# A change to a kernel

A Trainium2 kernel in raw Bass. Each change is traced through the code before it is run; then its result is given, and at the end why.

## The inputs

From the reference program:

~~~python
D_MODEL = 1024
BATCH = 1
SEQ = 512
DEPTH = 2
CHUNK = 64
Q_BLOCK = 128
A_HEADS = 8
A_HEAD_DIM = 64
A_WIDTH = A_HEADS * A_HEAD_DIM
IDX_HEADS = 8
IDX_DIM = 64
TOPK_MAX = 256
B_HEADS = 8
B_Q_LORA = 384
B_KV_LORA = 256
B_NOPE = 64
B_ROPE = 32
B_QK = B_NOPE + B_ROPE
B_V = 64
B_WIDTH = B_HEADS * B_V
ROPE_BASE = 10000.0
REL_BUCKETS = 32
REL_MAX_DIST = 128
D_FF = 2816
CONV_W = 3
EPS = 1e-6
IN_SIZES = (A_WIDTH, A_WIDTH, A_WIDTH,
            IDX_HEADS * IDX_DIM, IDX_DIM, IDX_HEADS,
            B_Q_LORA, B_KV_LORA, B_ROPE,
            D_MODEL, D_MODEL)
IN_COLS = 3 * A_WIDTH + IDX_HEADS * IDX_DIM + IDX_DIM + IDX_HEADS + B_Q_LORA + B_KV_LORA + B_ROPE + 2 * D_MODEL
DEPTH_2 = 1
HEAD_DIM = 64
DIL_PATTERNS = ((128, 1), (512, 4), (2048, 16))
DIL_BLOCK = 128
B_KV_HEADS = 2
B_GROUP = B_HEADS // B_KV_HEADS
CMP_LEN = 32
CMP_STRIDE = 16
CMP_HIDDEN = 128
SEL_BLOCK = 64
SEL_TOPN = 16
SEL_Q_CHUNK = 64
CMP_OVERLAP = (1.0, 2.0, 2.0, 2.0, 1.0)
WIN_LEN = 512
def setup_inputs(seed=0):
    out = dict(first_inputs(seed))
    for name, value in second_inputs(seed + 1).items():
        if name != "x":
            out[name + "_2"] = value
    return out
def setup_inputs(seed=0):
    import zlib
    import numpy as np
    out = dict(_drawn_inputs(seed))
    spreads = {}
    factors = {'rel_bias': 4.186,
     'norm_mix': 2.941,
     'a_q_norm': 8.0,
     'a_k_norm': 8.0,
     'b_cq_norm': 8.0,
     'b_ckv_norm': 8.0,
     'b_q_norm': 8.0,
     'b_k_norm': 8.0,
     'b_gate': 8.0,
     'conv_b': 4.359,
     'norm1_g_2': 8.0,
     'rel_bias_2': 5.532,
     'cmp_k_b1_2': 23.528,
     'cmp_v_b1_2': 64.0,
     'norm2_g_2': 4.819,
     'norm_f_g_2': 7.439}
    for name, (base, spread) in spreads.items():
        noise = np.random.default_rng([zlib.crc32(name.encode()), seed]).standard_normal(out[name].shape)
        drawn = base * np.exp(spread * noise) if base else spread * noise
        out[name] = jnp.asarray(drawn.astype(out[name].dtype))
    for name, factor in factors.items():
        out[name] = (out[name] * factor).astype(out[name].dtype)
    return out
~~~

## The kernel

This version passes the check below. Parts that the changes do not touch are left out, as marked.

~~~python
from contextlib import ExitStack
import numpy as np
import concourse.bass as bass
from concourse import mybir
F32 = mybir.dt.float32
F32R = mybir.dt.float32r
ALU = mybir.AluOpType
ACT = mybir.ActivationFunctionType
P = 128
S = 512
D = 1024
DC = D // P
LAYERS = 2
HEADS = 8
# ... lines 15 to 29 left out
WT = 8
# ... lines 31 to 34 left out
WIN = 2 * P * 2 + P
PC_MIX = 0
# ... lines 37 to 77 left out
BESIDE_INDEX = [("cq", 0), ("cq", 1), ("cq", 2), ("ckv", 0), ("ckv", 1), ("qa", 0), ("qa", 1), ("qa", 2), ("qa", 3)]
INDEX_COUNT = (4, 4, 2, 2, 2, 2, 2, 3, 3)
SQUARES = [("cq", k) for k in range(QLC)] + [("ckv", k) for k in range(KVLC)]
SQUARES += [("qa", c) for c in range(4)] + [("kr", 0)] + [("qn", c) for c in range(4)] + [("qr", r) for r in range(2)]
SQUARES += [("kn", c) for c in range(4)] + [("ka", c) for c in range(4)]
SQUARE_AT = {k: n for n, k in enumerate(SQUARES)}
SQUARE_SLOTS = 4
WIDTHS = dict(cq=QL, ckv=KVL, qa=HD, ka=HD, kr=QK, qn=QK, qr=QK, kn=QK)
ROW_NORMS = ("lat", "b", "qk")
ROW_STAT = dict(lat=1, qk=0, b=1)
SPREADS_B = [(k, c) for c in range(4) for k in ("qn", "kn", "qr", "kr") if c < 2 or k[1] == "n"]
SPREADS_A = [(k, c) for c in range(4) for k in ("qa", "ka")]
SPREADS = ["cq", "ckv"] + SPREADS_B + SPREADS_A
SPREAD_AT = {k: n for n, k in enumerate(SPREADS)}
V2 = 2 * P + 24
# ... lines 93 to 99 stand in the diff
    t += [(("qn", 0), "a")] + [(("qp", r), "v") for r in range(2)] + [(("qn", c), "a") for c in range(1, 4)]
    t += [(("kn", c), "a") for c in range(4)] + [(("ka", c), "a") for c in range(4)]
    t += [(("va", b), "a") for b in range(QB)]
    for n in range(QB):
        t += attention_tiles(ITEMS_1[2 * n:2 * n + 2]) + [(("vb", n), "a")]
# ... lines 105 to 109 left out
    for part, (first, n) in enumerate(HALVES):
        t += [(("up", j), "v") for j in range(2 * first, 2 * (first + n))]
        t += [(("down", part, j), "v") for j in range(DC)]
# ... lines 113 to 121 left out
    for part, (first, n) in enumerate(HALVES):
# ... lines 123 to 138 left out
MIX, FFN = 0, 1
# ... lines 140 to 157 left out
class Section:
    def __init__(self, sem, name, passes, tiles, items):
# ... lines 160 to 163 left out
        for n, (key, eng) in enumerate(tiles):
# ... lines 165 to 173 left out
        self.taken = {"v": sem(name + "tile_taken_v"), "a": sem(name + "tile_taken_a")}
# ... lines 175 to 182 left out
    def tile_no(self, key):
        return self.index[key]
    def wait_done(self, eng, L, key):
        eng.wait_ge(self.tile_done, L * self.tiles + self.index[key] + 1)
    def wait_taken(self, eng, L, key):
        who, c = self.release[self.index[key]]
        eng.wait_ge(self.taken[who], L * self.count[who] + c)
def cols(ap, first, n=1):
    return ap[:, first:first + n]
def two_blocks_kernel(nc, x_t, stream, w1, w2, par1, par2, consts, rows32, rows8, tables, spread, out_t, rows, scratch):
    with ExitStack() as ctx:
        def sb(name, shape, dt=F32):
            return ctx.enter_context(nc.sbuf_tensor(name, shape, dt))
        def sem(name):
            return ctx.enter_context(nc.semaphore(name))
# ... lines 198 to 215 left out
        psum = [ctx.enter_context(nc.psum_tensor(f"out_tile{i}", [P, S], F32)) for i in range(4)]
        turn = [ctx.enter_context(nc.psum_tensor(f"turned{i}", [P, S], F32)) for i in range(2)]
        stat = [ctx.enter_context(nc.psum_tensor(f"stat{i}", [P, S], F32)) for i in range(2)]
        def chunks(first, n):
            return arena[:, first:first + n, :]
        def parts(hi, lo, step=1):
# ... lines 222 to 225 left out
        qa, ka, va, vb = chunks(0, 4), chunks(4, 4), chunks(8, 4), chunks(12, 4)
        h_mix = parts(24, 54)
# ... lines 228 to 230 left out
        qi, ki = chunks(32, 4), chunks(36, 1)
        misc, kr_all = chunks(37, 1), chunks(38, 1)
# ... lines 233 to 235 left out
        cq, ckv = parts(40, 43), parts(46, 48)
# ... lines 237 to 240 left out
        mix_rstd = chunks(53, 1)
# ... lines 242 to 260 left out
        bias_parts = ((stat[1], 0, HEADS, 0, 0, S), (psum[2], 0, 2 * HEADS, HEADS, WIN, S),
# ... lines 262 to 270 left out
        A = Section(sem, "one_", LAYERS, plan_first(), ITEMS_1)
        B = Section(sem, "two_", 1, plan_second(), ITEMS_2)
# ... lines 273 to 281 left out
        rows_ready = sem("rows_ready")
# ... lines 283 to 328 left out
        h_ready = sem("h_ready")
# ... lines 330 to 335 left out
        conv_seed = sem("conv_seed")
        silu_done = sem("silu_done")
        hid_done = sem("hid_done")
        merged_done = sem("merged_done")
        gelu_arg = sem("gelu_arg")
        gelu_tanh = sem("gelu_tanh")
        gelu_done = sem("gelu_done")
        gates_ready = sem("gates_ready")
        waited = sem("waited")
        out_ready = sem("out_ready")
        out_done = sem("out_done")
        block = ctx.enter_context(nc.Block())
        def row_slot(key):
            n = SQUARE_AT[key] % SQUARE_SLOTS
            return sq[:, n, :] if n < 3 else work[:, 5, :]
        def prob(n, width):
            n %= PROBS
            return work[:, n, 0:width] if n < 6 else sq[:, n - 6, 0:width]
        def block_bank(n):
            return (turn + stat)[n]
        def latent_bank(name, k):
            return (stat[1] if k % 2 == 0 else turn[1 if name == "cq" else 0])[:, :]
        def plain(eng):
            eng.sem_inc(waited, 1)
# ... lines 360 to 364 left out
        def _(sp):
# ... lines 366 to 378 left out
            sp.wait_ge(rows_ready, len(bias_parts))
# ... lines 380 to 394 left out
        def _(pe):
            state = {"block": 0, "begin": False}
            def matmul(out, lhs, rhs, start, stop, **kw):
                for n, (l, r) in enumerate(((lhs[1], rhs[0]), (lhs[0], rhs[1]), (lhs[0], rhs[0]))):
                    ins = pe.matmul(out, l, r, start=start and n == 0, stop=stop and n == 2, **kw)
                    if state["begin"]:
                        ins.then_inc(weights_begun, 1)
                        state["begin"] = False
                return ins
            def stage(sec, L, tiles, base):
# ... lines 405 to 415 left out
                def bank(key):
                    n = sec.tile_no(key)
                    if n >= 4:
                        eng, c = sec.release[n - 4]
                        pe.wait_ge(sec.taken[eng], L * sec.count[eng] + c)
                    return psum[n % 4]
                def linear(key, rhs, nk, m=P, ready=None, signal=h_ready, after={}):
                    ps = bank(key)
                    for k in range(nk):
                        w = weight()
                        if ready is not None:
                            pe.wait_ge(signal, ready + (k + 1))
                        ins = matmul(ps[0:m, :], (w[0][:, 0:m], w[1][:, 0:m]), rhs(k), start=(k == 0), stop=(k == nk - 1))
                        if k == nk - 1:
# ... lines 430 to 436 stand in the diff
                            beside[k]()
                        for ps in banks:
# ... lines 439 to 445 stand in the diff
                            ins.then_inc(h_used, 1)
                def token_major(name, lhs, nk, width=S, beside=None):
                    for k in range(nk):
                        if beside is not None and k in beside:
                            beside[k]()
                        w = weight(wide=4)
                        for b in range(QB):
                            ps = bank((name, b)) if k == 0 else psum[sec.tile_no((name, b)) % 4]
                            ins = matmul(ps[:, 0:width], lhs(k, slice(b * P, (b + 1) * P)), [part[:, 0:width] for part in w], start=(k == 0),
                                         stop=(k == nk - 1))
                            if k == nk - 1:
                                ins.then_inc(sec.tile_done, 1)
                def norm_sum(L, which):
                    norms.wait_added(pe, L, which, DC - 2)
                    plain(pe)
                    pe.matmul(stat[which % 2][:, :], ones, newton[:, :], start=True, stop=False)
                    norms.wait_square(pe, L, which, DC - 1)
                    plain(pe)
                    pe.matmul(stat[which % 2][:, :], ones, sq[:, (DC - 1) % 3, :], start=False, stop=True)\
                      .then_inc(norms.square_used, 1)
# ... lines 466 to 472 left out
                def head_sums(name, at, bank, first, last):
                    for c in range(4):
                        row_wait((name, c))
                        pe.matmul(stat[bank][32 * c:32 * c + 32, :], cols(cst, C_PAIR + at, 32), row_slot((name, c)),
                                  start=first, stop=last, skip_group_check=True).then_inc(row_used, 1)
# ... lines 478 to 487 left out
                def spread_rows(key, norm):
                    n = SPREAD_AT[key]
                    pe.wait_ge(row_ready, L * len(ROW_NORMS) + ROW_NORMS.index(norm) + 1)
# ... lines 491 to 502 left out
                def attention(score, values, turned, keys, beside={}, ready=None, opening=None):
                    items, group = sec.items, 0
                    for i in range(sec.pairs + LAG_PV):
                        if i in beside:
                            beside[i]()
                        if i < sec.pairs:
                            pair = items[2 * i:2 * i + 2]
                            banks = [bank(("score",) + item) for item in pair]
# ... lines 511 to 521 left out
                        if i >= LAG_PV:
# ... lines 523 to 531 left out
                            nk, width = keys(pair[0])
                            for k in range(nk):
                                for e in range(2):
                                    ins = pe.matmul(stat[group % 2][e * HD:(e + 1) * HD, b * P:(b + 1) * P],
# ... lines 536 to 538 left out
                                                    stop=(closes(pair[0]) and k == nk - 1), skip_group_check=True)
                            ins.then_inc(sec.pv_done, 1)
                            group += closes(pair[0])
                def linear_tiles(key, rhs, nk, ready=None, signal=None):
                    linear_pair((key(0), key(1)), rhs, nk, ready=ready, signal=signal)
                    for j in range(2, DC):
                        linear(key(j), rhs, nk)
                return weight, bank, (linear, linear_pair), token_major, norm_sum, attention, linear_tiles, row_sums()
            pe.nop().then_inc(weights_begun, 1)
            pe.wait_ge(load_first, 16)
            pe.wait_ge(load_small, 16 * NSMALL)
            for bank, to, rows_n, table, at, width in bias_parts:
                pe.matmul(bank[0:rows_n, to:to + width], tab[:, table:table + rows_n], onehot[:, at:at + width],
                          start=True, stop=True).then_inc(rows_done, 1)
            with pe.Fori(0, LAYERS) as L:
                state["block"] = 0
# ... lines 555 to 565 stand in the diff
                    for b in range(QB):
# ... lines 567 to 573 stand in the diff
                    if n == 0:
                        turn_weights()
                    if key == ("ckv", 0):
                        latent_sums("cq", QLC, 0)
                    for q in index_batch(n):
                        b, h = INDEX[q]
                        r = slice(h % 2 * HD, h % 2 * HD + HD)
                        pe.matmul(bank(("idx", b, h))[:, 0:(b + 1) * P], qi[r, h // 2, b * P:(b + 1) * P],
                                  ki[r, 0, 0:(b + 1) * P], start=True, stop=True).then_inc(A.tile_done, 1)
                    if key == ("qa", 0):
                        latent_sums("ckv", KVLC, 1)
                    if key == ("qa", 2):
                        spread_rows("cq", "lat")
                    if key == ("qa", 3):
                        spread_rows("ckv", "lat")
                for key, lhs in ((("krr",), ident), (("krp",), perm)):
                    ps = bank(key)
# ... lines 591 to 601 left out
                for r in range(2):
                    ps = bank(("qp", r))
                    pe.wait_ge(rope_raw, L * 2 + r + 1)
                    plain(pe)
                    pe.matmul(ps[:, :], perm, qr[:, r, :], start=True, stop=True).then_inc(A.tile_done, 1)
# ... lines 607 to 636 left out
                def values(b):
                    def products():
# ... lines 639 to 641 left out
                        ps = bank(("vb", b))
# ... lines 643 to 661 left out
                def score1(banks, pair):
                    kind, h, b = pair[0]
                    keys, queries = slice(0, (b + 1) * P), slice(b * P, (b + 1) * P)
# ... lines 665 to 703 left out
                for part, (first, n) in enumerate(HALVES):
                    n0 = A.tile_no(("up", 2 * first))
                    v0, at = A.release[n0][1], state["block"]
                    if part == 0:
                        linear_pair((("up", 0), ("up", 1)), h_ffn, DC, ready=L * 5 * DC + 3 * DC,
                                    beside={2: lambda: norm_sum(L, FFN)}, used=True)
                        linear_pair((("up", 2), ("up", 3)), h_ffn, DC, ready=L * 5 * DC + 4 * DC)
                        state["block"] = at
                    with pe.Fori(1 - part, n // 2) as i:
                        for s in (0, 2):
                            for k in range(DC):
                                for e in range(2):
                                    if k == 0:
                                        pe.wait_ge(A.taken["v"], L * A.count["v"] + i * 4 + (v0 + s + e - 4))
# ... lines 718 to 723 left out
                    linear_tiles(lambda j: ("down", part, j), parts(*hid), n, L * FC + first, hid_done)
                assert A.tiles % 4 == 0, A.tiles
                pe.wait_ge(A.taken["a"], L * A.count["a"] + A.count["a"])
                pe.wait_ge(A.taken["v"], L * A.count["v"] + A.count["v"] - 2)
                pe.wait_ge(A.turn_taken, L * A.turns + A.turns)
            state["block"] = 0
            weight, bank, lines, token_major, norm_sum, attention, linear_tiles, _ = stage(B, 0, 0, LAYERS * W1_TILES)
            linear, linear_pair = lines
            linear_pair((("aq", 0), ("aq", 1)), h_mix, DC, ready=LAYERS * 5 * DC,
                        beside={2: lambda: norm_sum(LAYERS, MIX)}, used=True)
# ... lines 734 to 820 left out
            def score2(banks, pair):
                kind, h, b = pair[0]
                keys, queries = slice(0, (b + 1) * P), slice(b * P, (b + 1) * P)
# ... lines 824 to 846 left out
            for part, (first, n) in enumerate(HALVES):
                n0 = B.tile_no(("gate", first))
                v0, a0, at = B.release[n0 + 1][1] - 1, B.release[n0][1] - 1, state["block"]
                if part == 0:
                    linear_pair((("gate", 0), ("upp", 0)), h_ffn, DC, ready=LAYERS * 5 * DC + 2 * DC,
                                beside={2: lambda: norm_sum(LAYERS, FFN)}, used=True)
                    linear_pair((("gate", 1), ("upp", 1)), h_ffn, DC, ready=LAYERS * 5 * DC + 3 * DC)
                    state["block"] = at
                with pe.Fori(1 - part, n // 2) as i:
                    for s in (0, 2):
                        pe.wait_ge(B.taken["a"], i * 2 + (a0 + s // 2 - 1))
                        pe.wait_ge(B.taken["v"], i * 2 + (v0 + s - 3))
                        for k in range(DC):
                            for e in range(2):
                                if (k, e) == (0, 1):
                                    pe.wait_ge(B.taken["v"], i * 2 + (v0 + s // 2 - 1))
# ... lines 863 to 868 left out
                linear_tiles(lambda j: ("down", part, j), parts(*hid), n, LAYERS * FC + first, hid_done)
            norm_sum(LAYERS + 1, MIX)
        @block.scalar
        def _(act):
            act.dma_start(p1[:, :], par1).then_inc(load_p1, 16)
            for dst, src in ((onehot[:, 0:2 * WIN], rows32), (tab[:, :], tables), (rowmask[:, 0:2 * WIN], rows8)):
                act.dma_start(dst, src).then_inc(load_small, 16)
            act.dma_start(spread_in, spread).then_inc(load_spread, 16)
            act.dma_start(p2[:, :], par2).then_inc(load_p2, 16)
            def load_strips(dst, t, signal):
# ... lines 879 to 882 left out
                act.dma_start(dst[:, :, :], src).then_inc(signal, 16)
# ... lines 884 to 887 left out
            def raw_upper(base, k, gain, dst):
                plain(act)
                act.activation(dst(k)[0], x[:, k, :], ACT.Identity, scale=gain(k))
                if k >= 2:
                    act.wait_ge(h_ready, base + (k - 1))
                    plain(act)
                act.activation(turn[k % 2][:, :], x[:, k, :], ACT.Identity, scale=gain(k)).then_inc(raw_done, 1)
            def root(L, which):
# ... lines 896 to 899 left out
                act.activation(rstd[:, :], rstd[:, :], ACT.Copy, scale=-0.5 / D).then_inc(norms.root_halved, 1)
            def load_table(function):
                act.activation(small[:, 100:101], eps, function)
            def row_square_of(L, key, src):
# ... lines 904 to 906 left out
                act.activation(row_slot(key), src, ACT.Square, scale=WIDTHS[key[0]] ** -0.5).then_inc(row_square, 1)
            def row_root_of(L, norm, rows=P):
                n = ROW_NORMS.index(norm)
                act.wait_ge(row_used, L * len(SQUARES) + SQUARE_AT[dict(lat=("ckv", 1), qk=("ka", 3), b=("kn", 3))[norm]] + 1)
                if n >= 1:
                    act.wait_ge(row_ready, L * len(ROW_NORMS) + n)
                act.activation(rstd[0:rows, :], stat[ROW_STAT[norm]][0:rows, :], ACT.Abs_reciprocal_sqrt, scale=1.0,
# ... lines 914 to 920 stand in the diff
                            act.wait_ge(h_used, used + (k + 1))
                        else:
# ... lines 923 to 928 stand in the diff
                act.activation(dst, psum[sec.tile_no(key) % 4][0:rows, :], ACT.Copy).then_inc(sec.taken["a"], 1)
            def attention(sec, L, turned, width, beside={}):
                items = sec.items
                def take_turned(m):
                    kind, h, b = items[m]
# ... lines 934 to 937 left out
                    act.activation(turned[:, m % (2 * SLOTS), 0:w], turn[m % 2][:, 0:w], ACT.Copy)\
                       .then_inc(sec.turn_taken, 1)
                def exponential(n):
                    sec.wait_taken(act, L, ("score",) + items[n])
                    w = width(items[n])
                    act.activation(prob(n, w), prob(n, w), ACT.Exp, scale=-1.0,
# ... lines 944 to 955 left out
            def first_upper(k):
                raw_upper(0, k, lambda k: cols(p1, PC_MIX + k), h_mix)
            for k in range(DC):
                if k % (DC // XPARTS) == 0:
                    act.wait_ge(load_x[k // (DC // XPARTS)], 16)
                square(0, MIX, k)
                if k == 3:
                    first_upper(0)
                    first_upper(1)
            for k in range(2, DC):
                first_upper(k)
            act.wait_ge(load_first, 16)
            with act.Fori(0, LAYERS) as L:
# ... lines 969 to 982 stand in the diff
                act.activation(ki[HD:P, 0, :], both[HD:P, :], ACT.Copy).then_inc(A.taken["a"], 1)
                def latent_upper(name, n, dst):
                    m = ("cq", "ckv").index(name)
                    for k in range(n):
                        count = L * (QLC + KVLC) + m * QLC + k + 1
                        act.wait_ge(latent_raw, count)
                        act.activation(dst(k)[0], latent_bank(name, k), ACT.Copy).then_inc(latent_hi, 1)
                for n, key in enumerate(BESIDE_INDEX):
                    square_and_take(key, work[:, n, :] if n < 5 else qa[:, key[1], :])
                    for q in index_batch(n):
                        idx = ("idx",) + INDEX[q]
                        w = (idx[1] + 1) * P
                        ps = psum[A.tile_no(idx) % 4][:, 0:w]
                        A.wait_done(act, L, idx)
                        act.activation(ps, ps, ACT.Relu).then_inc(index_relu, 1)
# ... lines 998 to 1003 left out
                for r in range(2):
                    A.wait_done(act, L, ("uqr", r))
                    act.activation(qr[:, r, :], psum[A.tile_no(("uqr", r)) % 4][:, :], ACT.Copy).then_inc(rope_raw, 1)
# ... lines 1007 to 1029 left out
                act.activation(stat[1][:, :], psum[A.tile_no(("pb", 0)) % 4][:, :], ACT.Copy).then_inc(A.taken["a"], 1)
                for j in range(DC):
                    for g, name in ((1, "gb"), (0, "ga")):
# ... lines 1033 to 1036 left out
                        act.activation(work[:, 2 * (j % 2) + g, :], psum[A.tile_no((name, j)) % 4][:, :], ACT.Sigmoid,
                                       bias=p1[:, bass.ds(c, 1)]).then_inc(A.taken["a"], 1)
# ... lines 1039 to 1044 left out
                norm_upper(L * 3 * DC + 2 * DC, h_ffn, L * 2 * (DC - 1) + DC - 1, lambda: A.wait_done(act, L, ("up", 1)))
                act.wait_ge(scaled, L * 2 + 2)
                for part, (first, n) in enumerate(HALVES):
                    n0 = A.tile_no(("up", 2 * first))
                    v0 = A.release[n0][1]
                    with act.Fori(0, n // 2) as i:
                        for s in range(4):
                            act.wait_ge(A.tile_done, L * A.tiles + i * 4 + (n0 + s + 1))
                            c = L * PC_N + i * 16 + (PC_CONV + 8 * first + 4 * s)
                            act.activation(work[:, s, :], psum[(n0 + s) % 4][:, :], ACT.Identity,
                                           scale=p1[:, bass.ds(c + 2, 1)], bias=p1[:, bass.ds(c + 3, 1)])\
                               .then_inc(conv_seed, 1)
                            if s >= 2:
                                g = 2 * (s - 2) + 1
                                act.wait_ge(A.taken["v"], L * A.count["v"] + i * 4 + (v0 + g))
                                act.activation(work[:, s + 2, :], work[:, g, :], ACT.Silu).then_inc(silu_done, 1)
                        act.wait_ge(hid_done, L * FC + i * 2 + (first + 2))
                for k in range(DC):
                    A.wait_taken(act, L, ("down", 1, k))
# ... lines 1064 to 1068 left out
            norm_upper(LAYERS * 3 * DC, h_mix, LAYERS * 2 * (DC - 1), lambda: B.wait_done(act, 0, ("aq", 1)))
            def block_uppers(first):
                for n in range(first, first + 2):
                    act.wait_ge(blocks_raw, n + 1)
                    act.activation(blocks_hi[:, :, 32 * n:32 * n + 32],
                                   block_bank(n)[:, :].rearrange("p (k n) -> p k n", n=32), ACT.Copy).then_inc(blocks_upper, 1)
            def first_group(name, dst):
                B.wait_done(act, 0, (name,))
                ps = psum[B.tile_no((name,)) % 4]
# ... lines 1078 to 1086 left out
            for n in range(8):
# ... lines 1088 to 1091 left out
                act.activation(turn[n % 2][:, :], w1_in[:, n, :], ACT.Copy).then_inc(w1_upper, 1)
# ... lines 1093 to 1096 left out
            act.activation(turn[0][:, 0:P + HD], w2_in, ACT.Copy).then_inc(w1_upper, 1)
# ... lines 1098 to 1106 left out
            act.activation(work[:, 3, 0:P], work[:, 2, 0:P], ACT.Tanh, scale=GELU_C).then_inc(gelu_tanh, 1)
            act.wait_ge(compressed_done, 1)
            act.activation(k_cmp[:, 0, 0:64], turn[1][:, 0:64], ACT.Copy)
            act.activation(v_cmp[:, 0, 0:P], turn[1][:, 64:64 + P], ACT.Copy).then_inc(compressed_copied, 1)
            load_table(ACT.Exp)
            load_strips(strips_b, 2, strips_branch_in)
            for b in range(QB):
                act.wait_ge(cmp_masked, b + 1)
                act.activation(work[:, b, 0:2 * P], work[:, b, 0:2 * P], ACT.Exp, scale=-1.0).then_inc(cmp_exp, 1)
            for b in range(QB):
                act.wait_ge(cmp_turn, b + 1)
                act.activation(cmp_turned[:, :, b * P:(b + 1) * P],
                               block_bank(b)[:, 0:2 * P].rearrange("p (g q) -> p g q", q=P), ACT.Copy).then_inc(cmp_taken, 1)
            def take_keys():
                act.wait_ge(keys_done, 1)
                act.activation(ak[:, 3, :], stat[1][:, :], ACT.Copy).then_inc(keys_taken, 1)
# ... lines 1123 to 1133 left out
            for part, (first, n) in enumerate(HALVES):
                n0 = B.tile_no(("gate", first))
                with act.Fori(0, n // 2) as i:
                    for s in (0, 2):
                        act.wait_ge(B.tile_done, i * 4 + (n0 + s + 1))
                        act.activation(work[:, s, :], psum[(n0 + s) % 4][:, :], ACT.Silu).then_inc(B.taken["a"], 1)
                    act.wait_ge(hid_done, i * 2 + (LAYERS * FC + first + 2))
            for k in range(DC):
                B.wait_taken(act, 0, ("down", 1, k))
# ... lines 1143 to 1145 left out
        def _(dve):
            def took(ins, sec):
                ins.then_inc(sec.taken["v"], 1)
            def tile(sec, L, key):
                sec.wait_done(dve, L, key)
                return psum[sec.tile_no(key) % 4]
# ... lines 1152 to 1155 left out
            def inverse_root(L, which):
                ps = stat[which % 2][:, :]
# ... lines 1158 to 1167 left out
            def row_inverse_root(L, norm, rows=P):
                t, both = stat[ROW_STAT[norm]][0:rows, :], rows_both[0:rows, :]
                dve.wait_ge(row_root, L * len(ROW_NORMS) + ROW_NORMS.index(norm) + 1)
# ... lines 1171 to 1185 left out
            def apply_rows(L, key, dst, src, gain):
                factor = spread_wait(L, key)
                dve.scalar_tensor_tensor(out=dst, in0=src, scalar=gain, in1=factor, op0=ALU.mult, op1=ALU.mult)\
# ... lines 1189 to 1194 left out
                dve.tensor_tensor(newton[:, :] if k == DC - 2 else total, sq[:, 0, :] if k == 1 else total,
                                  sq[:, k % 3, :], ALU.add).then_inc(norms.square_added, 1)
                dve.drain()
            def raw_lower(count, k, dst):
                hi, lo = dst(k)
                dve.wait_ge(raw_done, count + (k + 1))
                plain(dve)
                dve.tensor_tensor(lo, turn[k % 2][:, :], hi.bitcast(F32), ALU.subtract).then_inc(h_ready, 1)
            def residual(sec, L, key, norm=None, raw=None):
                for j in range(DC + 1):
                    early = norm and not raw and j == DC - 1
                    if early:
                        add_square(norm[0], norm[1], j - 1)
                    if j < DC:
                        took(dve.tensor_tensor(x[:, j, :], tile(sec, L, key(j))[:, :], x[:, j, :], ALU.add), sec)
                    if raw and j >= 1:
# ... lines 1211 to 1219 stand in the diff
                    plain(dve)
                    dve.tensor_tensor(ps, ps, scale, ALU.mult).then_inc(scaled, 1)
            def norm_input(base, gain, scale, dst, pair=None, keep=newton[:, :], pair_at=3):
                for k in range(DC + 1):
                    if k < DC:
                        if k >= 2:
                            dve.drain()
                        dve.scalar_tensor_tensor(out=turn[k % 2][:, :], in0=x[:, k, :], scalar=gain(k), in1=scale,
                                                 op0=ALU.mult, op1=ALU.mult).then_inc(normed, 1)
                    if k >= 1:
                        hi, lo = dst(k - 1)
                        dve.wait_ge(normed_hi, base + k)
                        dve.tensor_tensor(lo, turn[(k - 1) % 2][:, :], hi.bitcast(F32), ALU.subtract).then_inc(h_ready, 1)
                    if k == pair_at and pair is not None:
                        dve.tensor_copy(keep, scale)
                        dve.drain()
                        pair(keep)
            def attention(sec, L, bias, width, gate, target, beside):
                items, group = sec.items, 0
                for i in range(sec.pairs + LAG_PV):
                    beside(i)
                    if i < sec.pairs:
                        for n in (2 * i, 2 * i + 1):
                            ps = tile(sec, L, ("score",) + items[n])
# ... lines 1244 to 1249 left out
                    if 1 <= i <= sec.pairs:
# ... lines 1251 to 1260 left out
                        scale = gate(items[n])
                        dve.tensor_scalar(part, part, column, scale, ALU.mult,
                                          ALU.bypass if scale is None else ALU.mult).then_inc(sec.prob_odd, 1)
# ... lines 1264 to 1269 left out
            def p1col(L, c, rows=P):
                return p1[0:rows, bass.ds(L * PC_N + c, 1)]
            for k in range(DC):
                add_square(0, MIX, k, newton[:, :])
                if k == 3:
                    raw_lower(0, 0, h_mix)
                    raw_lower(0, 1, h_mix)
            for k in range(2, DC):
                raw_lower(0, k, h_mix)
            dve.wait_ge(rows_done, len(bias_parts))
            for bank, to, rows_n, table, at, width in bias_parts:
                dve.scalar_tensor_tensor(out=biasrow[0:rows_n, at:at + width], in0=bank[0:rows_n, to:to + width], scalar=-1.0,
                                         in1=rowmask[0:rows_n, at:at + width], op0=ALU.mult, op1=ALU.add)\
                   .then_inc(rows_ready, 1)
            for l in range(LAYERS):
                for c, factor in ((PC_AQ, -HD ** -0.5), (PC_BQ, -QK ** -0.5), (PC_BQR, -QK ** -0.5)):
                    c += l * PC_N
                    dve.tensor_scalar(p1[:, c:c + 1], p1[:, c:c + 1], factor, None, ALU.mult)
            dve.drain()
            dve.wait_ge(load_cst, 16)
            dve.tensor_copy(ident_r[:, :], ident)
            dve.wait_ge(load_spread, 16)
            dve.tensor_copy(spread_r[:, :], spread_in)
# ... lines 1293 to 1300 stand in the diff
                dve.wait_ge(index_weights, L + 1)
                weights = turn[0][:, 0:QB * 32].rearrange("p (b h) -> p b h", h=32)[:, :, 0:HEADS]
                dve.tensor_scalar(wi, weights, HEADS ** -0.5 * HD ** -0.5, None, ALU.mult)
                dve.drain()
                def add_index(n):
                    for q in index_batch(n):
                        b, h = INDEX[q]
                        w = (b + 1) * P
                        total, rel = sel[:, b - 1, 0:w], psum[A.tile_no(("idx", b, h)) % 4][:, 0:w]
                        dve.wait_ge(index_relu, L * len(INDEX) + q + 1)
                        if h == 0:
                            took(dve.tensor_scalar(total, rel, wi[:, b, h:h + 1], None, ALU.mult), A)
                        else:
                            took(dve.scalar_tensor_tensor(out=total, in0=rel, scalar=wi[:, b, h:h + 1], in1=total,
# ... lines 1315 to 1336 left out
                def latent_input(name, n, column, dst):
                    m, factor = ("cq", "ckv").index(name), spread_wait(L, name)
                    for k in range(n + 1):
                        if k < n:
# ... lines 1341 to 1343 left out
                            ins = dve.scalar_tensor_tensor(out=latent_bank(name, k), in0=chunk, scalar=p1col(L, column + k),
# ... lines 1345 to 1349 left out
                        if k >= 1:
                            hi, lo = dst(k - 1)
                            dve.wait_ge(latent_hi, L * (QLC + KVLC) + m * QLC + k)
                            ins = dve.tensor_tensor(lo, latent_bank(name, k - 1), hi.bitcast(F32), ALU.subtract)
# ... lines 1354 to 1357 left out
                def rotate(dst, tmp, turned):
                    took(dve.tensor_tensor(dst, tile(A, L, turned)[:, :], sin, ALU.mult), A)
                    dve.drain()
                    dve.tensor_tensor(dst, dst, tmp, ALU.add).then_inc(rope_ready, 1)
# ... lines 1362 to 1383 left out
                def apply_two(keys, count):
                    for name, c in keys:
                        dst = buffers[name][:, c, :]
# ... lines 1387 to 1426 left out
                scale = inverse_root(L, FFN)
                norm_input(L * 3 * DC + 2 * DC, lambda k: p1col(L, PC_FFN + k), scale, h_ffn,
                           lambda kept: scale_pair(A, L, (("up", 0), ("up", 1)), kept))
                for part, (first, n) in enumerate(HALVES):
                    n0 = A.tile_no(("up", 2 * first))
                    with dve.Fori(0, n // 2) as i:
# ... lines 1433 to 1438 left out
                        for s in range(4):
                            dve.wait_ge(conv_seed, L * 2 * FC + i * 4 + (2 * first + s + 1))
                            ps = psum[(n0 + s) % 4]
                            c = L * PC_N + i * 16 + (PC_CONV + 8 * first + 4 * s)
                            dve.scalar_tensor_tensor(out=work[:, s, 1:S], in0=ps[:, 0:S - 1],
                                                     scalar=p1[:, bass.ds(c + 1, 1)], in1=work[:, s, 1:S],
# ... lines 1445 to 1450 left out
                            took(dve.scalar_tensor_tensor(out=t[:, 2:S], in0=ps[:, 0:S - 2],
                                                          scalar=p1[:, bass.ds(c, 1)], in1=work[:, s, 2:S],
                                                          op0=ALU.mult, op1=ALU.add), A)
                            if s == 2:
                                gated(0)
                        dve.drain()
                        gated(1)
                    if part == 0:
                        residual(A, L, lambda j: ("down", 0, j))
                residual(A, L, lambda j: ("down", 1, j), (L + 1, MIX), (L * 2 * DC + 2 * DC, h_mix))
            def scale_queries(scale):
                for c in range(2):
                    ps = tile(B, 0, ("aq", c))[:, :]
                    took(dve.scalar_tensor_tensor(out=aq[:, c, :], in0=ps, scalar=-HD ** -0.5, in1=scale, op0=ALU.mult,
                                                  op1=ALU.mult), B)
            scale = inverse_root(LAYERS, MIX)
            norm_input(LAYERS * 3 * DC, lambda k: cols(p1, LAYERS * PC_N + k), scale, h_mix, scale_queries, pair_at=DC)
            lower, upper = slice(0, HD), slice(HD, P)
            def block_tokens(name, first):
                ps = tile(B, 0, (name,))
                for g, half in enumerate((lower, upper)):
                    out = block_bank(first + g)[:, :].rearrange("p (a j n) -> p a j n", j=8, n=32)
                    dve.memset(out[:, :, :, 31:32], 0.0)
                    tokens = ps[half, :].rearrange("p (n j l) -> p l j n", j=8, l=2)
                    for l, to in enumerate((lower, upper)):
                        for a in range(2):
                            at = p2[to, P2_POS + 8 * a:P2_POS + 8 * a + 8].unsqueeze(2).to_broadcast([HD, 8, 31])
                            ins = dve.tensor_tensor(out[to, a, :, 0:31], tokens[:, l, :, a:a + 31], at, ALU.add)
# ... lines 1479 to 1487 left out
            def second_group(n, name, dst):
                ps = tile(B, 0, (name,))
# ... lines 1490 to 1503 left out
            for n in range(9):
                dve.wait_ge(w1_upper, n + 1)
                raw, upper_part, lower_part = (turn[n % 2][:, :], w1_hi[:, n, :], w1_lo[:, n, :]) if n < 8 else \
                    (turn[0][:, 0:P + HD], w2_hi, w2_lo)
                dve.tensor_tensor(lower_part, raw, upper_part.bitcast(F32), ALU.subtract).then_inc(w1_ready, 1)
            for b in range(QB):
                ps = tile(B, 0, ("v2", b))
# ... lines 1511 to 1598 left out
            scale = inverse_root(LAYERS, FFN)
            norm_input(LAYERS * 3 * DC + DC, lambda k: cols(p2, P2_N2 + k), scale, h_ffn,
                       lambda kept: scale_pair(B, 0, (("gate", 0), ("upp", 0)), kept))
            for part, (first, n) in enumerate(HALVES):
                n0 = B.tile_no(("gate", first))
                a0 = B.release[n0][1] - 1
                with dve.Fori(0, n // 2) as i:
                    for s in (1, 3):
                        dve.wait_ge(B.tile_done, i * 4 + (n0 + s + 1))
                        dve.wait_ge(B.taken["a"], i * 2 + (a0 + s // 2 + 1))
# ... lines 1609 to 1614 left out
            last = inverse_root(LAYERS + 1, MIX)
# ... lines 1616 to 1620 left out
        def _(pool):
# ... lines 1622 to 1657 left out
            with pool.Fori(0, LAYERS) as L:
# ... lines 1659 to 1669 left out
                pool.memset(maskb[0:64, S - 64:S], BIG).then_inc(maskb_ready, 1)
                pool.wait_ge(weights_split, L * W1_TILES + before)
                for n in range(before, go_on):
                    pool.wait_ge(landed[n % RING], place(n)[2])
                    pool.sem_inc(weights_hi, 1)
                    pool.sem_inc(weights_split, 1)
                for n in range(0, A.turns, 2):
# ... lines 1677 to 1680 left out
                    if n == A.turns // 4 + 2:
                        pool.wait_ge(strips_in, L * 16 + 16)
                        plain(pool)
                        pool.memset(strips[0:64, :, S - 64:S], BIG).then_inc(strips_ready, 1)
# ... lines 1685 to 1687 left out
            first, last = LAYERS * W1_TILES, LAYERS * W1_TILES + W2_TILES - W2_BLOCKS["pad"] // WT
            ready = first + sum(W2_BLOCKS[k] for k in BEFORE_ATTENTION_2) // WT
            at, used = 0, {}
# ... lines 1691 to 1777 left out
def _blocks(w, order="col", width=P):
    k = w.shape[0] // P
    n = -(-w.shape[1] // width)
    out = np.zeros((n, k, P, P), w.dtype)
    for j in range(n):
        part = w[:, j * width:(j + 1) * width]
        out[j, :, :, :part.shape[1]] = part.reshape(k, P, part.shape[1])
# ... lines 1785 to 1793 stand in the diff
        pa_j, pb_j, ga_j, gb_j = (b.reshape(DC, -1, P, P)[j] for b in (pa, pb, ga, gb))
        gates = np.concatenate([gb_j, ga_j])
        out += [pb_j, pa_j, _paired(gates, DC)] if j == 0 else [gates, pb_j, pa_j]
    return np.concatenate(out)
def _ffn(first, second, down):
    out = []
    for at, n in HALVES:
        c = slice(at * P, (at + n) * P)
        pair = [_blocks(w[:, c]).reshape(n, DC, 1, P, P) for w in (first, second)]
        out += [np.concatenate(pair, axis=2).reshape(-1, P, P), _paired(_blocks(down[c]), n)]
    return out
def _twice(w):
    return np.concatenate([w, w], axis=1)
def _compressors(a):
    first = np.stack([a[k][0].reshape(16, P, P) for k in ("cmp_k_w1_2", "cmp_v_w1_2")], axis=1)
    second = np.concatenate([_twice(a["cmp_k_w2_2"][0]), a["cmp_v_w2_2"][0]], axis=1)
    return first.transpose(2, 0, 1, 3).reshape(P, 8, S), second
def _columns(v):
    return v.reshape(-1, P).T
def _stream(a):
    parts = []
    for l in range(LAYERS):
        z = a["w_in"][l]
        sizes = (512, 512, 512, 512, 64, 8, QL, KVL, ROPE, D, D)
# ... lines 1818 to 1824 stand in the diff
        parts += [turned, fill, straight[:2 * QLC], fill, straight[2 * QLC:], fill]
        ukv = a["b_w_ukv"][l].reshape(KVL, HEADS, 2, HD)
        parts += [_blocks(ukv[:, :, 0].reshape(KVL, -1))]
        parts += [_blocks(ka), _blocks(va, "row"), _blocks(ukv[:, :, 1].reshape(KVL, -1), "row")]
        parts += [np.zeros((W1_BLOCKS["pad"], P, P), z.dtype)]
        parts += [_merge(_blocks(a["w_proj_a"][l]), _blocks(a["w_proj_b"][l]), _blocks(ga), _blocks(gb))]
        up = a["w_up"][l]
        parts += [_paired(_blocks(a["w_out"][l]), DC)] + _ffn(up[:, :FF], up[:, FF:], a["w_down"][l])
# ... lines 1833 to 1835 left out
    parts += [_paired(_blocks(aq[:, :2 * P]), DC), _paired(_blocks(np.concatenate([kc, vc], axis=1)), DC)]
    q, keys = _blocks(bq), _blocks(ak)
    parts += [_blocks(ksl), _blocks(kw), q[:DC]]
    parts += [_blocks(np.concatenate([vsl, vw, gl, np.zeros((D, P), z.dtype)], axis=1), "row")]
# ... lines 1840 to 1867 left out
def kernel(**inputs):
# ... lines 1869 to 1892 left out
    rows = nc.dram_tensor("bias_kept", (3 * HEADS, WIN), F32, kind="Internal").ap()
# ... lines 1894 to 1897 left out
~~~

## The check

Each version is built for the chip and then run in the instruction-level simulator with its race detector on. The run must end, and the outputs must be finite and agree with the reference within bounds. A version can fail by a data race, a semaphore race, a deadlock, NaN or inf, wrong values, a read of memory that it has not written, or a refusal by the build. The simulator fills memory that was never written with NaN and refuses most reads of bytes that still belong to an earlier tile. The race detector takes semaphore waits and drains, with what follows from them, as order. Queue order serves between TensorE's matmuls and transposes, except in the row-tile case below; on another engine it does not order a compute instruction's write after an earlier compute instruction's read, whatever the distance. It also counts as data races, when nothing orders them, two engines on one PSUM bank and 32-partition quadrant, reads included; two matmuls from different row tiles of one tiling mode into one bank and quadrant; and two Pool instructions in which different Q7 cores both read or both write the same 16 partitions, the cores being counted from each operand's start partition. A wait on an engine's compute instruction covers its earlier compute instructions. Most reads of SBUF or PSUM bytes last written under another tensor's name are refused, padding included.

## Change 1, to the kernel above

~~~diff
--- before.py
+++ after.py
@@ -93,7 +93,7 @@
 def index_batch(n):
     return range(sum(INDEX_COUNT[:n]), sum(INDEX_COUNT[:n + 1]))
 def plan_first():
-    t = [(("qi", c), "v" if c < 2 else "a") for c in range(4)] + [(("misc",), "a")]
+    t = [(("qi", c), "a") for c in range(4)] + [(("misc",), "a")]
     for n, key in enumerate(BESIDE_INDEX):
         t += [(key, "a")] + [(("idx",) + INDEX[q], "v") for q in index_batch(n)]
     t += [(("krr",), "v"), (("krp",), "v")] + [(("uqr", r), "v") for r in range(2)]
@@ -430,7 +430,7 @@
                             ins.then_inc(sec.tile_done, 1)
                         if k in after:
                             after[k]()
-                def linear_pair(keys, rhs, nk, ready=None, signal=h_ready, beside={}, used=False):
+                def linear_pair(keys, rhs, nk, ready=None, signal=h_ready, beside={}, used=False, tokens=slice(0, S)):
                     banks = [bank(key) for key in keys]
                     for k in range(nk):
                         if k in beside:
@@ -439,7 +439,7 @@
                             w = weight()
                             if ready is not None and ps is banks[0]:
                                 pe.wait_ge(signal, ready + (k + 1))
-                            ins = matmul(ps[:, :], w, rhs(k), start=(k == 0), stop=(k == nk - 1))
+                            ins = matmul(ps[:, tokens], w, rhs(k, tokens), start=(k == 0), stop=(k == nk - 1))
                             if k == nk - 1:
                                 ins.then_inc(sec.tile_done, 1)
                         if used and k < nk - 1:
@@ -555,11 +555,10 @@
                 weight, bank, lines, token_major, norm_sum, attention, linear_tiles, sums = stage(A, L, W1_TILES, 0)
                 linear, linear_pair = lines
                 latent_sums, head_sums, rope_sums, spread_rows = sums
-                linear_pair((("qi", 0), ("qi", 1)), h_mix, DC, ready=L * 5 * DC, beside={2: lambda: norm_sum(L, MIX)},
-                            used=True)
                 pe.wait_ge(rows_ready, len(bias_parts))
-                linear_pair((("qi", 2), ("qi", 3)), h_mix, DC, ready=L * 5 * DC + DC)
-                linear(("misc",), h_mix, DC)
+                linear_pair([("qi", c) for c in range(4)], h_mix, DC, ready=L * 5 * DC,
+                            beside={2: lambda: norm_sum(L, MIX)}, used=True, tokens=slice(P, S))
+                linear(("misc",), h_mix, DC, ready=L * 5 * DC + DC)
                 def turn_weights():
                     A.wait_taken(pe, L, ("misc",))
                     plain(pe)
@@ -567,7 +566,6 @@
                         ins = pe.transpose(turn[0][:, b * 32:(b + 1) * 32], misc[0:32, 0, b * P:(b + 1) * P],
                                            ident[0:32, 0:32])
                     ins.then_inc(index_weights, 1)
-                    A.wait_taken(pe, L, ("qi", 1))
                     pe.wait_ge(index_keys, L + 1)
                 for n, key in enumerate(BESIDE_INDEX):
                     linear(key, h_mix, DC)
@@ -914,7 +912,7 @@
                                bias=eps[0:rows])
                 act.drain()
                 act.activation(newton[0:rows, :], rstd[0:rows, :], ACT.Square).then_inc(row_root, 1)
-            def norm_upper(base, dst, used=None, last=None):
+            def norm_upper(base, dst, used=None, last=None, beside={}):
                 for k in range(DC):
                     if used is not None:
                         if k < DC - 1:
@@ -923,6 +921,8 @@
                             last()
                     act.wait_ge(normed, base + (k + 1))
                     act.activation(dst(k)[0], turn[k % 2][:, :], ACT.Copy).then_inc(normed_hi, 1)
+                    if k in beside:
+                        beside[k]()
             def p1col(L, c):
                 return p1[:, bass.ds(L * PC_N + c, 1)]
             def take(sec, L, key, dst, rows=P):
@@ -969,14 +969,19 @@
                 def take_tile(key, dst, rows=P):
                     A.wait_done(act, L, key)
                     take(A, L, key, dst, rows)
+                def take_queries(c):
+                    def copy():
+                        A.wait_done(act, L, ("qi", c))
+                        act.activation(qi[:, c, P:S], psum[A.tile_no(("qi", c)) % 4][:, P:S], ACT.Copy)\
+                           .then_inc(A.taken["a"], 1)
+                    return copy
                 def square_and_take(key, dst):
                     A.wait_done(act, L, key)
                     row_square_of(L, key, psum[A.tile_no(key) % 4][:, :])
                     take(A, L, key, dst)
                 root(L, MIX)
-                norm_upper(L * 3 * DC, h_mix, L * 2 * (DC - 1), lambda: A.wait_done(act, L, ("qi", 1)))
-                for c in range(2, 4):
-                    take_tile(("qi", c), qi[:, c, :])
+                norm_upper(L * 3 * DC, h_mix, L * 2 * (DC - 1), lambda: A.wait_done(act, L, ("qi", 3)),
+                           {3 + c: take_queries(c) for c in range(4)})
                 A.wait_done(act, L, ("misc",))
                 both = psum[A.tile_no(("misc",)) % 4]
                 act.activation(misc[0:HD, 0, :], both[0:HD, :], ACT.Copy)
@@ -1211,9 +1216,6 @@
                         raw_lower(raw[0], j - 1, raw[1])
                     if norm and j >= 1 and not early:
                         add_square(norm[0], norm[1], j - 1)
-            def scale_index_queries(L, scale):
-                for c in range(2):
-                    took(dve.tensor_tensor(qi[:, c, :], tile(A, L, ("qi", c))[:, :], scale, ALU.mult), A)
             def scale_pair(sec, L, keys, scale):
                 for key in keys:
                     ps = tile(sec, L, key)[:, :]
@@ -1293,8 +1295,8 @@
             dve.wait_ge(load_p2, 16)
             with dve.Fori(0, LAYERS) as L:
                 scale = inverse_root(L, MIX)
-                norm_input(L * 3 * DC, lambda k: p1col(L, PC_MIX + k), scale, h_mix,
-                           lambda kept: scale_index_queries(L, kept), mix_rstd[:, 0, :], DC)
+                norm_input(L * 3 * DC, lambda k: p1col(L, PC_MIX + k), scale, h_mix, lambda kept: None,
+                           mix_rstd[:, 0, :], DC)
                 A.wait_taken(dve, L, ("misc",))
                 plain(dve)
                 dve.tensor_copy(ki[0:HD, 0, :], ki[HD:P, 0, :]).then_inc(index_keys, 1)
@@ -1785,9 +1787,9 @@
     if order == "row":
         out = out.transpose(1, 0, 2, 3)
     return out.reshape(n * k, P, P)
-def _paired(blocks, k):
-    first = blocks[:2 * k].reshape(2, k, P, P).transpose(1, 0, 2, 3).reshape(-1, P, P)
-    return np.concatenate([first, blocks[2 * k:]])
+def _paired(blocks, k, n=2):
+    first = blocks[:n * k].reshape(n, k, P, P).transpose(1, 0, 2, 3).reshape(-1, P, P)
+    return np.concatenate([first, blocks[n * k:]])
 def _merge(pa, pb, ga, gb):
     out = []
     for j in range(DC):
@@ -1818,7 +1820,7 @@
         qa, ka, va, qi, ki, wi, cq, ckv, kr, ga, gb = np.split(z, np.cumsum(sizes)[:-1], axis=1)
         mixed = np.zeros((D, P), z.dtype)
         mixed[:, 0:8], mixed[:, 32:64], mixed[:, 64:128] = wi, kr, ki
-        parts += [_paired(_blocks(qi[:, :2 * P]), DC), _paired(_blocks(qi[:, 2 * P:]), DC), _blocks(mixed), _blocks(cq), _blocks(ckv), _blocks(qa)]
+        parts += [_paired(_blocks(qi), DC, 4), _blocks(mixed), _blocks(cq), _blocks(ckv), _blocks(qa)]
         uq = a["b_w_uq"][l].reshape(QL, HEADS, QK)
         fill = np.zeros((W1_BLOCKS["fill"] // 3, P, P), z.dtype)
         turned, straight = _blocks(uq[:, :, HD:].reshape(QL, -1)), _blocks(uq[:, :, :HD].reshape(QL, -1))
~~~

### Trace

**Step 1. Hunks in order.**
- `plan_first`: qi tiles 0 and 1 change releaser from "v" to "a". Tile numbers stay; release counts shift.
- `linear_pair`: new `tokens`, passed to `ps[:, tokens]` and `rhs(k, tokens)`.
- PE layer head: two qi pairs become one group of four over psum[0..3], columns 128..511, raw h. `rows_ready` wait moves ahead; `misc` gets `ready=`.
- PE: `A.wait_taken(pe, L, ("qi", 1))` removed.
- `norm_upper`: new `beside`.
- ACT: `take_queries(c)` copies to `qi[:, c, P:S]` beside k=3..6; `last` now waits for qi 3.
- DVE: `scale_index_queries` removed, and its call becomes `None`.
- Host: `_paired` gains `n`; the qi blocks use n=4.

**Step 2. Do the weight blocks match the new loop?** `_blocks(qi)` gives 4 x 8 blocks, column block outer. `reshape(4, k, ...).transpose(1, 0, ...)` makes k outer and the four columns inner. PE calls `weight()` for each bank within each k, so k=0 takes columns 0,1,2,3. There are 32 blocks before and after, and the remainder `blocks[32:]` is empty. Other callers keep n=2. The order matches.

**Step 3. Is `rhs(k, tokens)` a legal call?** `token_major` already calls `lhs(k, slice(...))`, with `h_mix` presumably among its operands. The body of `parts` is left out, but its result takes such a second argument there. The output `ps[:, 128:512]` is 384 fp32 columns, 1536 bytes in one bank. Four groups sit in four banks, so no `first_mm` clears another group's bits. The norm sum at k=2 goes to `stat[0]`. Legal.

**Step 4. Does dropping the rstd scale change the values?** qi is now raw, so each query's score row lacks its positive rstd factor. The product puts queries on partitions: lhsT is `qi[r, h // 2, b*P:...]` and the keys run along the free dimension. Relu commutes with a positive factor, and wi weights per query. The row is therefore scaled as a whole, and an ordering of keys within a row is preserved. The selection lines 1315 to 1336 are left out, so whether they use only order cannot be read. INDEX_COUNT sums to 24 = 3 blocks x 8 heads, and `sel[:, b - 1, ...]` points to b=1..3; columns 0..127 of qi are then never read. No fault is shown here.

**Step 5. Do the counts on h_used and taken hold?** `ins.then_inc(h_used, 1)` sits after the bank loop, once per k<7, so 7 increments remain. `norm_upper` waits for k+1 at k<7 and for qi 3 at k=7; PE reads h chunk k through bank 3 before that increment. ACT's qi takes occur at k=3,4,5,6, before misc, in plan order, so taken["a"] counts 1,2,3,4,5. `bank(("misc",))`, n=4, waits for taken["a"] at L*count+1. These counts agree.

**Step 6. Can take_queries(0) at k=3 deadlock?** ACT waits for qi 0 done. PE needs raw h_ready 1..8 and the norm sum at k=2, none of which needs ACT's later normed copies. DVE's normed work waits on ACT but PE's group does not wait on that. At L=0 the early `rows_ready` wait needs DVE's raw lowers and bias rows, fed by ACT's preamble and by PE's bias matmuls, which are issued earlier. No cycle appears in the printed lines.

**Step 7. Who orders the index product after ACT's qi writes, now that the qi 1 wait is gone?** PE waits for `index_keys`; DVE raises it after `A.wait_taken(dve, L, ("misc",))`. ACT's misc take follows the four qi copies, and a wait on an engine's compute instruction covers its earlier compute instructions. Ordered.

**Step 8. Are banks 2 and 3 free when the group starts at L=0?** `bias_parts` uses psum[2], which DVE reads. The `rows_ready` wait now precedes the group, so that read is covered for the first trip.

**Step 9. Are they free at L=1?** `bank(key)` waits only for n>=4, so qi 0..3 get no wait there. The end of the layer carries
`pe.wait_ge(A.taken["v"], L * A.count["v"] + A.count["v"] - 2)`.
All but two "v" takes are covered. The plan's printed tail is `("down", part, j)`, "v", for j=0..7, and `A.tiles % 4 == 0` puts down 4..7 of part 1 in psum[0..3]. The two uncovered takes are down 6 in psum[2] and down 7 in psum[3]. Could another wait cover them?

Before the change, qi 2 and 3 used these banks with `ready=L * 5 * DC + DC`, which is normed h. DVE makes that after its whole residual, so the missing two were covered.

Now the group waits for `ready + (k + 1)` with ready = L*5*DC: raw h. At k=0 it needs one raw lower. DVE's residual with `raw` runs take 0, take 1, raw_lower 0, take 2, raw_lower 1, and so on to take 6, raw_lower 5, take 7, raw_lower 6, raw_lower 7. One raw lower covers only takes 0 and 1. The count-2 wait covers takes 0..5.

Nothing in it reaches take 6 or 7.

**Step 10. Do the remaining waits between help?** `rows_ready` is met since L=0. `A.taken["a"]` and `A.turn_taken` concern ACT, whose counted takes precede the down phase. The weight waits concern Pool and DMA. The k=2 norm sum waits for added squares, but k=0 and k=1 have by then written all four banks. The wait on h_ready is made for `banks[0]` only; banks 1..3 follow directly.

So at the second trip PE's k=0 matmul writes psum[2] columns 128..511 with start=True while DVE's `tensor_tensor(x[:, 6, :], tile..., ADD)` reading psum[2] is unordered; psum[3] and down 7 are the same. The Trainium skill's page on PSUM says that TensorE and VectorE on the same bank and quadrant are not arbitrated and must be semaphore-guarded by bank.

**Step 11. The second section.** `linear_pair((("aq", 0), ("aq", 1)), ...)` still uses only banks 0 and 1, which the count-2 wait covers. The hazard belongs to layer 1 alone.

**Step 12. Weighing.** Weights, counts, keys and takes agree. The fault is the four-bank group starting on raw h while the layer-end wait leaves the last two residual takes open. No printed wait orders these accesses, so the detector should report a PSUM race at the start of layer 1. Wrong x or qi values would be a consequence behind it. The forecast is a data race.

Verdict before the run: it fails with a data race (chance of passing: 5 in 100).

### Result

The version failed with a data race.

~~~text
PsumBankConflict: PSUM bank conflict (core 0): PE WRITE(out_tile2) and the earlier DVE READ(out_tile2) both use PSUM bank 2, partitions 0-31, and nothing orders them: the earlier instruction is DVE instruction #735 and engine PE is only synchronized with DVE instructions through #732.
Prior Instruction I-12454 : DVE TensorTensor wait:S[one_tile_done]>=R[DVE_tmp_12451] out=[dt.float32@x_set+3072:[[4096, 128], [1, 512]]] in=[dt.float32@out_tile2_set:[[512, 128], [1, 512]], dt.float32@x_set+3072:[[4096, 128], [1, 512]]] op=AluOpType.add  update:S[one_tile_taken_v]++1
Current Instruction I-174 :  PE Matmult out=[dt.float32@out_tile2_set+128:[[512, 128], [1, 384]]] in=[dt.float32r@arena_r_set+12416:[[31744, 128], [1, 384]], dt.float32r@w_lo_set+256:[[2048, 128], [1, 128]]] start_tensor_calc=True stop_tensor_calc=False tile_size=(128, 128) tile_position=(0, 0) 
~~~

## Trying a fix

Steps 9 and 10 found it. PE's WRITE of out_tile2+128, 384 columns, is the qi 2 start matmul. DVE's READ with x+3072 is the add for down 6, #735; PE is ordered only through #732. The layer-end wait must cover both remaining takes, psum[3] included.

~~~diff
--- before.py
+++ after.py
@@ -723,5 +723,5 @@
                 assert A.tiles % 4 == 0, A.tiles
                 pe.wait_ge(A.taken["a"], L * A.count["a"] + A.count["a"])
-                pe.wait_ge(A.taken["v"], L * A.count["v"] + A.count["v"] - 2)
+                pe.wait_ge(A.taken["v"], L * A.count["v"] + A.count["v"])
                 pe.wait_ge(A.turn_taken, L * A.turns + A.turns)
             state["block"] = 0
~~~

The full count covers DVE's reads of down 6 and down 7 before the next trip writes any bank. Take 7 follows raw lowers and squares that, in the printed lines, need DVE and ACT but no later PE instruction, so no deadlock is expected. The next "v" take needs a tile issued after the wait, so the count is safe. The remaining risk is a hidden fault, mainly selection code in left-out lines that depends on the scale of qi. Chance of passing: 80 in 100.

The patched version passed the check.

The passing run confirms that the full count orders both adds before the next trip, and no second fault showed; the patched version was not run on a chip. It cures the fault but over-orders: `psum[0]` and `psum[1]` and the last trip, before `aq`, also wait, which this fault does not require. "The layer-end wait must cover" is too strong: the same full-count wait placed before the first `psum[2]` write would do. The freedom from deadlock partly rested on left-out square code.

## Why change 1 failed

Two engines on one PSUM bank and quadrant must be ordered; the rule comes from the Trainium skill's page on PSUM and the message. Before the change, tiles 2 and 3 came after the first pair, whose last raw wait already covers `raw_lower` 7 and so takes 6 and 7, and they waited again with `ready=L * 5 * DC + DC` for normed h, which DVE makes after its whole residual. A run on a chip could go wrong (not tried): the page says hardware does not arbitrate, and `start` could overwrite a tile before it is read.

The trace in hindsight. Steps 9 and 10 decided the case, and both hold. The conflict on bank 3 is not named by the message, but follows from the code. Step 4 left the order-only use of `sel` open because the selection lines are left out. The patched version keeps the unscaled queries, so its result supports that reading within the check. Step 3 rested on the unprinted body of `parts`; the build and the message show that the 384-column matmul was accepted. The trace named no second fault, and the run showed none.

To carry over. When a matmul group is widened to more PSUM banks and starts on an earlier signal, recount for each added bank which previous readers the remaining waits cover, including a loop-end wait that stops short of the last takes.
